# A change to a kernel

A Trainium2 kernel in raw Bass. Each change is traced through the code before it is run; then its result is given, and at the end why.

## The inputs

From the reference program:

~~~python
D_MODEL = 1024
BATCH = 1
SEQ = 512
DEPTH = 2
N_MEM = 256
EPS = 1e-6
SC_WIDTH = D_MODEL // 2
SC_GROUPS = 8
CONV_K = 3
POOL_WIDTH = D_MODEL // 2
POOL_WINDOWS = (2, 4, 8, 16)
POOL_GROUP = POOL_WIDTH // len(POOL_WINDOWS)
EVEN_IN = 3 * SC_WIDTH + POOL_WIDTH
EVEN_MIX = SC_WIDTH + POOL_WIDTH
ML_HEADS = 4
ML_HEAD_DIM = 128
ML_WIDTH = ML_HEADS * ML_HEAD_DIM
ML_CHUNK = 64
MLA_HEADS = 8
QK_NOPE = 64
QK_ROPE = 32
V_DIM = 64
Q_LORA = 384
KV_LORA = 256
MLA_WIDTH = MLA_HEADS * V_DIM
Q_BLOCK = 128
ROPE_THETA = 10000.0
ODD_SIZES = (ML_WIDTH, ML_WIDTH, ML_WIDTH, ML_WIDTH, 2 * ML_HEADS, Q_LORA, KV_LORA, QK_ROPE)
ODD_SPLIT = tuple(int(v) for v in np.cumsum(ODD_SIZES)[:-1])
ODD_IN = sum(ODD_SIZES)
ODD_MIX = ML_WIDTH + MLA_WIDTH
XA_HEADS = 4
XA_HEAD_DIM = 128
XA_WIDTH = XA_HEADS * XA_HEAD_DIM
FFN_HIDDEN = ((8 * D_MODEL + 3 * 256 - 1) // (3 * 256)) * 256
N_EVEN = (DEPTH + 1) // 2
N_ODD = DEPTH // 2
D_MIX = D_MODEL
N_DIRS = 2
DN_HEADS = 4
DN_DK = 128
def setup_inputs(seed=0):
    out = dict(first_inputs(seed))
    for name, value in second_inputs(seed + 1).items():
        if name != "x":
            out[name + "_2"] = value
    return out
def setup_inputs(seed=0):
    import zlib
    import numpy as np
    out = dict(_drawn_inputs(seed))
    spreads = {}
    factors = {'norm_xattn_g': 4.639,
     'mem_norm_g': 3.179,
     'od_q_norm_g': 8.0,
     'od_kv_norm_g': 6.548,
     'ffn1_norm_2': 3.444,
     'dn_norm_2': 19.439,
     'hy_f_freq_2': 8.0,
     'hy_norm_2': 13.217,
     'ffn2_norm_2': 5.882,
     'final_norm_2': 8.42}
    for name, (base, spread) in spreads.items():
        noise = np.random.default_rng([zlib.crc32(name.encode()), seed]).standard_normal(out[name].shape)
        drawn = base * np.exp(spread * noise) if base else spread * noise
        out[name] = __import__('jax').numpy.asarray(drawn.astype(out[name].dtype))
    for name, factor in factors.items():
        out[name] = (out[name] * factor).astype(out[name].dtype)
    return out
~~~

## The kernel

This version passes the check below. Parts that the changes do not touch are left out, as marked.

~~~python
from contextlib import ExitStack
import numpy as np
import concourse.bass as bass
from concourse import mybir
ALU = mybir.AluOpType
ACT = mybir.ActivationFunctionType
AX = mybir.AxisListType
F32 = mybir.dt.float32
F32R = mybir.dt.float32r
P = 128
S = 512
TC = S // P
# ... lines 13 to 22 left out
NEG = -1e30
# ... lines 24 to 28 left out
class Stage:
    def __init__(self, kind, name="", gain="", src="", dest="", out="", chunks=0, n=0, c0=0, d0=0, k0=0,
                 nb=0, kc=0, upb=1, bpu=1, scale=1.0, layer=0, step=0, half=False, whole=False, first=0, hold=False):
# ... lines 32 to 35 left out
        self.out, self.scale = out, scale
# ... lines 37 to 40 left out
        self.layer, self.step = layer, step
# ... lines 42 to 51 left out
def ffn(name, norm, scale):
    return [Stage("norm", gain=norm, src="X", c0=0, d0=0, chunks=KD),
            linear(name + "_gu", KF, KD, out="ffn"),
            linear(name + "_down", D // 256, KF, upb=3, out="resid", scale=scale, src="hid")]
def cross_attention(layer):
    return [Stage("mem", gain=f"mem{layer}", chunks=KD),
# ... lines 58 to 62 left out
            linear(f"xo{layer}", 4, 4, bpu=2, out="resid", scale=1.0, src="h")]
def schedule():
    stages = []
    stages += [Stage("norm", gain="mix0", src="X", c0=0, d0=0, chunks=KD), linear("ev_in", 8, KD, out="even"),
               Stage("even", chunks=8), linear("ev_out", 4, KD, out="resid", scale=1.0, src="h")]
    stages += cross_attention(0) + ffn("ffn0", "ffn0", 1.0)
    stages += [Stage("norm", gain="mix1", src="X", c0=0, d0=0, chunks=KD),
# ... lines 70 to 74 left out
               linear("od_out", 4, KD, out="resid", scale=1.0, src="h", whole=True)]
    stages += cross_attention(1) + ffn("ffn1", "ffn1", 1.0)
    for l in range(2):
        stages += ffn(f"b{l}f1", f"ffn1n{l}", 0.5)
        stages += [Stage("norm", gain=f"mixn{l}", src="X", c0=0, d0=0, chunks=KD),
# ... lines 80 to 92 left out
                   linear(f"b{l}out", 4, KD, out="resid", scale=1.0, src="h", whole=True)]
# ... lines 94 to 305 left out
def const2_columns():
    i = np.arange(P)
    negs = [np.where(i[None, :] < i[:, None], NEG, 0.0), np.where(i[None, :] > i[:, None], NEG, 0.0)]
    slow, fast = np.log(1e-2) / 1.5, np.log(1e-2) / 0.3
    deltas = np.abs(np.linspace(slow, fast, 512, dtype=np.float32)).astype(np.float64)
    parts = {"negs": np.concatenate(negs, 1), "triT": i[:, None] >= i[None, :],
# ... lines 312 to 362 left out
def build(nc, wall, xT, memT, params, consts, pos, poolw, params2, consts2, feats, decays, mats, filters, out):
# ... lines 364 to 369 left out
    with ctx:
# ... lines 371 to 415 left out
        RS = place("RS", [P, S], at=(nc.sbuf_usable_end - 4 * S) // 32 * 32 - 4 * S)
# ... lines 417 to 436 left out
        XS = put("XS", [P, 2, 3, TC])
# ... lines 438 to 447 left out
        MS = place("MS", [P, 3, TC], at=put.at[0] + 4 * 2 * S)
        COS = place("COS", [P, S], at=put.at[0])
        SIN = place("SIN", [P, S], at=put.at[0] + 4 * S)
        RS_OD = VM[:, 0, :]
# ... lines 452 to 468 left out
        ident4 = ident.unsqueeze(1).to_broadcast([P, TC, P])
# ... lines 470 to 476 left out
        ACC = ctx.enter_context(nc.psum_tensor("ACC", [P, 4, S], F32))
        MIX = ctx.enter_context(nc.psum_tensor("MIX", [P, 4, S], F32))
# ... lines 479 to 557 left out
        cv_done = sem("cv_done")
# ... lines 559 to 570 left out
        dn_gb = sem("dn_gb")
# ... lines 572 to 574 left out
        dn_dg = sem("dn_dg")
        dn_dt = sem("dn_dt")
# ... lines 577 to 695 left out
        negs = CON2[:, ccol2["negs"][0]:ccol2["negs"][0] + 2 * P].rearrange("p (d n) -> p d n", d=2)
# ... lines 697 to 704 left out
        DT = put("DT", [P, 4, 2, TC, P])
        G16 = put("G16", [P, TC, 16])
        GT = put("GT", [P, 11, 2, TC, 4])
        GL = put("GL", [P, 7, TC, 8])
# ... lines 709 to 763 left out
        def _(sp):
# ... lines 765 to 780 left out
            for st in stages:
                if st.kind == "delta":
                    L = st.layer
                    for h in range(4):
                        sp.wait_ge(dn_at, 4 * L + h + 1)
                        for b in range(4):
                            rows = slice(32 * b, 32 * b + 32)
                            for d in range(2):
                                sp.dma_start(blocks_in.rearrange("(d b h c) r x -> d b h r c x", d=2, b=4, h=4)[d, b, h],
                                             DT[rows, h, d, :, rows]).then_inc(blocks_sent, 16)
# ... lines 791 to 809 left out
        def _(pool):
# ... lines 811 to 815 left out
            for st in stages:
# ... lines 817 to 823 left out
                if st.kind == "delta":
                    l = st.layer
                    pool.wait_ge(block_done, st.b0)
                    pool.dma_start(FWK[:].rearrange("p a b c d -> p (a b c d)"), mats[:, 0:2048]).then_inc(kf_fwd, 16)
                    pool.wait_ge(kf_grown, 2 * l + 2)
                    pool.memset(BX[:], 0.0)
# ... lines 830 to 841 stand in the diff
                            pool.wait_ge(kf_sp, 4 * l + 2)
                            pool.memset(XIT[:, 1], 0.0).then_inc(dn_zero, 1)
                        pool.wait_ge(kf_ev, 8 * l + n + 1)
                        pool.dma_start(spectra[o, :, fc, 2 * i:2 * i + 2], (SQ, T)[i][:]).then_inc(kf_out[i], 16)
                    pool.wait_ge(kf_fd, 8 * l + 8)
                    for i in range(2):
# ... lines 848 to 856 left out
                if st.kind == "net" and st.step == 0:
# ... lines 858 to 871 left out
                    pool.tensor_tensor(WF[64:P, :, 0, :], WF[64:P, :, 0, :], grow[64:P].unsqueeze(1).to_broadcast([64, 2, S]), ALU.mult)\
# ... lines 873 to 876 left out
        def _(pe):
# ... lines 878 to 983 left out
            def joined_opening(st, norm):
                def products(j, ms, ks):
                    bank, slot = 2 * ((st.b0 + j) % 2), (st.u0 + j) % 2
                    for k in ks:
                        for m in ms:
                            c0 = (2 * k + m) * P
                            last = three(ACC[:, bank + m, :], WH[slot][:, c0:c0 + P], WL[slot][:, c0:c0 + P], HH[:, k, :], HL[:, k, :],
                                         k == 0, k == KD - 1)
                    return last
# ... lines 993 to 995 left out
                products(0, range(2), range(4))
# ... lines 997 to 999 left out
                products(1, [0], range(4))
                late_scale(norm)
                products(1, [1], range(4))
                for c in range(4):
                    pe.wait_ge(h_ready, norm.h0 + c + 1)
                    last = products(0, range(2), [4 + c])
                last.then_inc(unit_done, 1)
                products(1, range(2), range(4, 8)).then_inc(unit_done, 1)
            def cells_opening(st):
                cell = st.hall - 4
                def products(j, ms, ks):
                    bank, slot = 2 * ((st.b0 + j) % 2), (st.u0 + j) % 2
                    for k in ks:
                        for m in ms:
                            c0 = (2 * k + m) * P
                            last = three(ACC[:, bank + m, :], WH[slot][:, c0:c0 + P], WL[slot][:, c0:c0 + P], HH[:, k, :], HL[:, k, :],
                                         k == 4, k == 3)
                    return last
# ... lines 1018 to 1020 left out
                products(0, range(2), [4])
                head_squares(3)
                products(0, range(2), range(5, 8))
                pe.wait_ge(w_lo, st.u0 + 2)
                products(1, [1 - last_sums], range(4, 8))
# ... lines 1026 to 1028 left out
                products(1, [last_sums], range(4, 8))
                for k in range(4):
                    pe.wait_ge(h_ready, cell + k + 1)
                    last = products(0, range(2), [k])
                last.then_inc(unit_done, 1)
                products(1, range(2), range(4)).then_inc(unit_done, 1)
# ... lines 1035 to 1113 left out
            def pe_xattn(st):
# ... lines 1115 to 1124 left out
                def turn(h):
                    pe.wait_ge(xs_probs, o + h + 1)
                    if h >= 1:
                        pe.wait_ge(xs_copied, o + h)
                    for mc in range(MC):
                        for tc in range(TC):
                            mm = pe.transpose(MIX[:, mc, tc * P:tc * P + P],
                                              XP[:, h % 2, tc, mc * P:mc * P + P], ident)
                    mm.then_inc(xs_turned, 1)
# ... lines 1134 to 1144 left out
                turn(0)
                scores(3)
                turn(1)
                output(0)
                turn(2)
                output(1)
                turn(3)
                output(2)
                output(3)
            def pe_prep(st):
# ... lines 1155 to 1171 left out
                if st.step == 5:
# ... lines 1173 to 1176 left out
                    g8 = GL[:, 3]
# ... lines 1178 to 1180 left out
            def pe_delta(st):
                L = st.layer
                g8 = GL[:, 3]
                pe.wait_ge(block_done, st.b0)
                pe.wait_ge(dn_kn, 4 * L + 4)
                def sums_of_g(h):
# ... lines 1187 to 1193 stand in the diff
                                           tri if d == 0 else triT, start=True, stop=True)
                    mm.then_inc(dn_gb, 1)
                def products(h):
                    if h:
                        pe.wait_ge(dn_at, 4 * L + h)
                    for c in range(TC):
                        cs = slice(c * P, c * P + P)
                        mm = pe.matmul(ACC[:, 2 + c // 2, 256 * (c % 2):256 * (c % 2) + 256], DQ[:, 4 + h, cs],
                                       DQ[:, h:h + 5:4, cs], start=True, stop=True)
                    mm.then_inc(dn_kq, 1)
                def turn(h):
                    if h == 0:
                        pe.wait_ge(silu_done, 2 * L + 2)
                    else:
                        pe.wait_ge(dn_kv, 4 * L + h)
                    for c in range(TC):
                        pe.transpose(MIX[:, 0, c * P:c * P + P], DQ[:, 4 + h, c * P:c * P + P], ident)
                        mm = pe.transpose(MIX[:, 1, c * P:c * P + P], DQ[:, 8 + h, c * P:c * P + P], ident)
                    mm.then_inc(dn_tok, 1)
# ... lines 1213 to 1217 left out
                def left(p, a, lev):
# ... lines 1219 to 1226 left out
                    for c in range(TC):
                        for d in range(2):
                            for near, far in joined(d, lev):
                                mm = pe.matmul(ACC[far, 2 * a + d, columns(c, near)], DT[near, h, d, c, far], XI[near, d, TC * h + c, near],
# ... lines 1231 to 1304 left out
                                           stop=(s == TC - 1), skip_group_check=True)
                    if s == TC - 1:
                        mm.then_inc(dn_o, 1)
                def filters_made(o, q):
                    p, kc = q // 2, q % 2
                    bank = (ACC[:, 0:2], MIX[:, 2:4], MIX[:, 0:2], ACC[:, 2:4])[q]
                    if o:
# ... lines 1312 to 1318 stand in the diff
                        pe.wait_ge(dn_at, 4 * L + 4)
                    first = 1 + p + 2 * P * kc
                    for k in range(2):
                        mm = pe.matmul(bank[:, k, :], HD[:, first:first + 2 * P - 1:2], WF[:, o, k, :], start=True, stop=True)
                    mm.then_inc(kf_f, 1)
                def filter_spectrum(o, fc):
# ... lines 1325 to 1338 left out
                sums_of_g(1)
                turn(0)
                products(0)
                sums_of_g(2)
                turn(1)
                products(1)
# ... lines 1345 to 1357 stand in the diff
                pe.wait_ge(kf_fwd, 16 * (L + 1))
                for o in range(2):
                    for fc in range(2):
                        filter_spectrum(o, fc)
                pe.wait_ge(kf_ev, 8 * L + 6)
                keep_clock(ACC[:, 0, :], 12)
# ... lines 1364 to 1505 left out
            def pe_mla(st):
# ... lines 1507 to 1527 left out
                def turn(h):
                    pe.wait_ge(ma_probs, h + 1)
                    if h:
                        pe.wait_ge(ma_copied, 3 * h)
                    for kcs in ((0,), (1, 3), (2,)):
                        if kcs == (2,):
                            pe.wait_ge(ma_copied, 3 * h + 1)
                        for kc in kcs:
                            for tc in range(kc, TC):
                                mm = pe.transpose(causal_turned(kc)[:, (tc - kc) * P:(tc - kc) * P + P], MP[:, tc, kc * P:kc * P + P], ident)
                        mm.then_inc(ma_turned, 1)
# ... lines 1539 to 1550 left out
                turn(0)
                for h in range(1, 8):
                    if h < 7:
                        scores(h + 1)
                    turn(h)
                    output(h - 1)
                output(7)
            def pe_mlstm(st):
                pe.wait_ge(ma_copied, 24)
                pe.wait_ge(ml_acts, 3)
                def head(h):
                    if h:
                        pe.wait_ge(ml_decay, h)
                    pe.matmul(MIX[:, 0, :], ident[64:68, 64 + h:65 + h].to_broadcast([4, P]), FROW, start=True, stop=True)
                    pe.matmul(MIX[:, 1, :], ident[64:68, 64 + h:65 + h].to_broadcast([4, P]), FROW, start=True, stop=False)
# ... lines 1566 to 1573 left out
                def sums(h):
# ... lines 1575 to 1589 left out
                for h in range(3):
                    head(h + 1)
                    sums(h)
# ... lines 1593 to 1595 left out
                sums(3)
# ... lines 1597 to 1617 left out
        def _(act):
# ... lines 1619 to 1627 left out
            def act_linear(st):
                def period(i):
                    for j in in_period(st, i):
# ... lines 1631 to 1677 left out
                        if st.out in ("conv5", "conv3"):
                            act.wait_ge(block_done, b + 1)
                            for m in range(2):
                                ch = i * 4 + (2 * (st.first + j) + m)
                                dst = DEST[st.dest][:, bass.ds(ch, 1), :].rearrange("p a n -> p (a n)")
                                if st.out == "conv5":
                                    a = act.activation(dst, CVT[:, j, m, :], ACT.Copy,
                                                       scale=PAR2[:, bass.ds(ch + (pcol[f"conv5{st.layer}"][0] + 24), 1)])
                                else:
                                    a = act.activation(dst, CVT[:, j, m, :], ACT.Identity,
                                                       scale=PAR2[:, bass.ds(ch + (pcol[f"conv3{st.layer}"][0] + 12), 1)],
                                                       bias=PAR2[:, bass.ds(ch + pcol[f"conv3b{st.layer}"][0], 1)])
# ... lines 1690 to 1704 left out
            def late_hi(st, first, end):
# ... lines 1706 to 1712 left out
                for c in range(first, end):
# ... lines 1714 to 1720 left out
                    act.activation(HH[:, slot_of(st, c), :], X[:, c, :], ACT.Copy, scale=gain_of(st, c)).then_inc(h_hi, 1)
# ... lines 1722 to 1746 left out
            def act_root(st):
                act.wait_ge(sq_used, st.su0 + (1 if st.paired else st.n))
                act.activation(RN[:, 0, :], MIX[:, 0, 0:TC], ACT.Sqrt, bias=EPSC[:], scale=1.0 / (P * st.n)).then_inc(root_ready, 1)
# ... lines 1750 to 1780 left out
            def act_xattn(st):
                o = st.nth * XH
                def exponents(h):
# ... lines 1784 to 1786 left out
                    for tc in range(TC):
                        src = ACC[:, 2 * (h % 2):2 * (h % 2) + 2, :].rearrange("p a (b n) -> p (a b) n", b=2)[:, tc]
                        a = act.activation(XP[:, h % 2, tc, :], src, ACT.Exp, bias=XS[:, h % 2, 0, tc:tc + 1],
                                           scale=float(P) ** -0.5, accum_out=XS[:, h % 2, 1, tc:tc + 1])
# ... lines 1791 to 1810 left out
            def gate_softplus():
                act.wait_ge(ml_gates, 1)
                step(act.activation(GROW, GROW, ACT.Exp, scale=-1.0))
                act.activation(GROW, GROW, ACT.Ln, bias=ONES[64:68, 0:1]).then_inc(ml_acts, 1)
# ... lines 1815 to 1820 left out
            def latent_roots():
                act.wait_ge(sq_used, latent.su0 + 1)
                act.activation(RN[:, 0, :], MIX[:, 0, 0:TC], ACT.Sqrt, bias=EPSC[:], scale=1.0 / (3 * P))
                act.activation(RN[:, 5, :], MIX[:, 0, TC:2 * TC], ACT.Sqrt, bias=EPSC[:], scale=1.0 / (2 * P)).then_inc(root_ready, 1)
# ... lines 1825 to 1834 left out
            def memory_root():
                act.wait_ge(mem_pe, 1)
                act.activation(RN[:, 0, 0:MC], MIX[:, 0, 0:MC], ACT.Sqrt, bias=EPSC[:], scale=1.0 / D).then_inc(mem_act, 1)
            def act_silu_qk(st):
                act.wait_ge(cv_done, 12 * st.nth + 6)
# ... lines 1840 to 1842 left out
            def act_prep(st):
# ... lines 1844 to 1852 left out
                if st.step == 3:
# ... lines 1854 to 1856 left out
                    act.activation(GL[:, 0], G16[:, :, 0:8], ACT.Sigmoid)
                    act.activation(GL[:, 2], GL[:, 1], ACT.Exp, scale=-1.0)
                    act.activation(GL[:, 4, 0, :], PAR2[:, pcol[f"alog{L}"][0]:pcol[f"alog{L}"][0] + 8], ACT.Exp).then_inc(dn_ge, 1)
                    act.wait_ge(dn_ge, 4 * L + 2)
                    act.activation(GL[:, 6], GL[:, 0], ACT.Ln)
                    act.activation(GL[:, 5], GL[:, 2], ACT.Ln, bias=ONES[:, 0:1]).then_inc(dn_ge, 1)
# ... lines 1863 to 1867 left out
                if st.step == 5:
                    act.wait_ge(dn_gc, 2 * L + 2)
                    for k in range(3):
                        a = act.activation(GT[:, 3 + k], GT[:, k], ACT.Exp)
                    a.then_inc(dn_ge, 1)
            def act_delta(st):
                L = st.layer
                act.wait_ge(block_done, st.b0)
                EG = GT[:, 3]
# ... lines 1877 to 1884 stand in the diff
                    act.activation(T[:, h % 2, :], sums[:, 1, :], ACT.Exp).then_inc(dn_e1, 1)
                def copy_tokens(h):
                    o = 4 * L + h
                    act.wait_ge(dn_tok, o + 1)
                    act.wait_ge(dn_kq, o + 1)
                    act.activation(DQ[:, 4 + h:9 + h:4, :], MIX[:, 0:2, :], ACT.Copy).then_inc(dn_kv, 1)
                def grown_keys(p, a):
# ... lines 1892 to 1896 left out
                    for d in range(2):
                        for c in range(TC):
                            k = act.activation(KG[:, a, d, c, :], DQ[:, 4 + h, c * P:c * P + P], ACT.Copy, scale=EG[:, d, c, h:h + 1])
# ... lines 1900 to 1903 left out
                def copy_keys(p, a):
                    act.wait_ge(dn_uw, 4 * L + 2 * p + a + 1)
                    act.activation(WT[:, 2 * p + a].rearrange("p d c n -> p d (c n)"), ACC[:, 2 * a:2 * a + 2, :], ACT.Copy,
                                   scale=-1.0).then_inc(dn_wt, 1)
# ... lines 1908 to 2015 left out
            def key_roped():
                act.wait_ge(rope_done, 1)
                act.activation(KM[64:96, :, :], SQ[0:32, 0, :].unsqueeze(1).to_broadcast([32, 8, S]), ACT.Copy).then_inc(rope_act, 1)
# ... lines 2019 to 2023 left out
            def act_mla(st):
                act.wait_ge(ml_columns, 1)
                act.activation(LA[:].rearrange("p a b -> p (a b)"), MIX[:, 3, 0:16], ACT.Copy)
                act.activation(LN0[:], MIX[:, 3, 16:32], ACT.Exp).then_inc(ml_acts, 1)
                for h in range(8):
# ... lines 2029 to 2035 left out
                    for tc in (1, 3, 2, 0):
                        a = act.activation(MP[:, tc, 0:P * (tc + 1)], causal_scores(h)[tc], ACT.Exp, bias=MS[:, 0, tc:tc + 1],
                                           scale=96.0 ** -0.5, accum_out=MS[:, 1, tc:tc + 1])
# ... lines 2039 to 2055 left out
            def act_mlstm(st):
                act.wait_ge(ml_acts, 3)
                for h in range(4):
# ... lines 2059 to 2061 left out
                    for kc in range(TC):
                        a, n = COFF[kc], S - kc * P
                        d = act.activation(LE[:, a:a + P], MIX[:, 1, kc * P:kc * P + P], ACT.Exp, bias=LA[:, kc, h:h + 1])
                        if n > P:
                            act.activation(LE[:, a + P:a + n], MIX[:, 0, (kc + 1) * P:S], ACT.Exp, bias=LA[:, kc, h:h + 1])
# ... lines 2067 to 2093 left out
        def _(v):
            step = Steps(v, dve_step)
            fin = Steps(v, fin_step)
            def split_lo(n, add, i, st=None):
                v.wait_ge(w_hi, n + add + 1)
                cols = unit_columns(n, add, st)
                v.tensor_tensor(WL[n % 2][:, 0:cols], RAW[n % 2][:, 0:cols], WH[n % 2][:, 0:cols], ALU.subtract).then_inc(w_lo, 1)
            def dve_linear(st):
                per = {"ffn": 2, "even": 7, "conv5": 14, "conv3": 6}.get(st.out, 0)
                n0 = step.n + st.opens
                scale = RS_OD if st.name[:3] == "od_" else RS[:]
                scale2 = scale.unsqueeze(1).to_broadcast([P, 2, S])
# ... lines 2106 to 2115 left out
                def period(i):
                    if not (st.opens and isinstance(i, int) and i == 0) and not unrolled(st):
                        step.n = i * per + n0
                    for j in in_period(st, i):
# ... lines 2120 to 2143 left out
                        if st.opens and isinstance(i, int) and i == j == 0:
                            split_lo(st.u0 + 2, 0, i)
                            v.wait_ge(scale_ready, st.norm.nrm + 1)
                            step(v.tensor_copy(scale, MIX[:, 1, :]))
                        two = ACC[:, 2 * pair:2 * pair + 2, :]
                        off = i * (2 * st.bpu) + (j + (st.first if st.out == "fm" else 0))
                        if st.out in ("conv5", "conv3"):
# ... lines 2151 to 2158 left out
                            for k in taps:
                                for m in range(2):
# ... lines 2161 to 2167 left out
                                    if k == taps[-1] and m == 1:
                                        tap.then_inc(cv_done, 1)
                                    else:
                                        step(tap)
                            v.wait_ge(cv_done, cv)
                        elif st.out == "fm" and st.half and isinstance(off, int) and off == st.nb - 1:
                            v.tensor_tensor(DEST[st.dest][:, 2 * off, :], two[:, 0, :], scale, ALU.mult).then_inc(block_done, 1)
# ... lines 2175 to 2191 left out
                        elif st.out == "tm" and st.scaled:
                            v.tensor_tensor(DEST[st.dest][:, :, bass.ds(off * 256, 256)],
                                            two.rearrange("p a (b n) -> p (a b) n", b=2),
                                            RN[:, 4, :].unsqueeze(2).to_broadcast([P, TC, 256]), ALU.mult).then_inc(block_done, 1)
# ... lines 2196 to 2203 left out
                        elif st.out == "resid":
                            x2 = X[:, bass.ds(off * 2, 2), :]
                            v.scalar_tensor_tensor(x2, two, st.scale, x2, ALU.mult, ALU.add).then_inc(block_done, 1)
# ... lines 2207 to 2213 left out
                        elif st.out == "ffn":
                            f = i * 2 + (st.ffn * KF + j)
                            v.tensor_tensor(SG[:], two[:, 0, :], scale, ALU.mult).then_inc(gate_ready, 1)
                            if not (isinstance(i, int) and f < 2):
                                v.wait_ge(hid_ready, f - 1)
                            v.tensor_tensor(T[:, j, :], two[:, 1, :], scale, ALU.mult).then_inc(block_done, 1)
# ... lines 2220 to 2224 left out
                            v.tensor_tensor(HIDL[:, bass.ds(off, 1), :], T[:, j:j + 1, :], HIDH[:, bass.ds(off, 1), :],
                                            ALU.subtract).then_inc(hid_ready, 1)
# ... lines 2227 to 2229 left out
                        elif st.out == "even" and j == 0:
                            v.wait_ge(ev_gc, i + 1)
                            v.tensor_tensor(EV_U[:], two[:, 1, :], scale, ALU.mult).then_inc(block_done, 1)
                            v.wait_ge(block_done, b + 1)
                            step(v.tensor_tensor(EV_U[:], EV_U[:], EV_GC[:], ALU.mult))
                            step(v.tensor_tensor(EV_U[:], EV_U[:], scale, ALU.mult))
# ... lines 2236 to 2239 left out
                            if i == 3:
                                v.wait_ge(mem_pe, 2)
                                v.tensor_tensor(MEM[:], MEM[:], MIX[:, 1, 0:M_MEM].unsqueeze(1).to_broadcast([P, KD, M_MEM]), ALU.mult)\
                                    .then_inc(mem_dve, 1)
                                v.wait_ge(mem_dve, 3)
                        elif st.out == "even":
                            ya, one = EV_YA[:, bass.ds(i, 1), :], scale.unsqueeze(1)
                            step(v.tensor_tensor(ya, two[:, 0:1, :], one, ALU.mult))
                            step(v.tensor_tensor(ya, ya, EV_CV[:].unsqueeze(1), ALU.mult))
# ... lines 2249 to 2260 left out
            def chunks(h0, n, produce, dests, width=S):
                for c in range(n + 1):
# ... lines 2263 to 2266 left out
                    if c:
                        v.wait_ge(h_hi, h0 + c)
                        v.tensor_tensor(HL[:, dests[c - 1], 0:width], T[:, (h0 + c - 1) % 2, 0:width],
                                        HH[:, dests[c - 1], 0:width], ALU.subtract).then_inc(h_ready, 1)
# ... lines 2271 to 2286 left out
            def dve_diag(st):
# ... lines 2288 to 2302 left out
                v.tensor_tensor(DIAG.rearrange("p (a b) -> p a b", a=TC), ident4,
                                total.unsqueeze(2).to_broadcast([P, TC, P]), ALU.mult).then_inc(diag_ready, 1)
# ... lines 2305 to 2307 left out
            def late_chunks(st, first, end):
                for c in range(first, end):
                    if st.b0 == 0 and c == 2:
                        v.wait_ge(w_hi, 1)
                        v.tensor_tensor(WL[0][:, 8 * P:], RAW[0][:, 8 * P:], WH[0][:, 8 * P:], ALU.subtract).then_inc(w_lo, 1)
# ... lines 2313 to 2315 left out
                    v.scalar_tensor_tensor(HL[:, slot_of(st, c), :], X[:, c, :], gain_of(st, c), HH[:, slot_of(st, c), :], ALU.mult, ALU.subtract)\
# ... lines 2317 to 2322 left out
            def fused_scales():
# ... lines 2324 to 2326 left out
                v.tensor_tensor(T[:, 1, :].rearrange("p (a b) -> p a b", a=TC), ident4,
                                RN[:, 4, :].unsqueeze(2).to_broadcast([P, TC, P]), ALU.mult)
# ... lines 2329 to 2363 left out
            def pooled_values(at):
# ... lines 2365 to 2373 left out
                step(v.scalar_tensor_tensor(EV_PD[:, at, 16:S], src[:, 16:S], 1.0 / w, EV_XB[:, at, 16:S], ALU.mult, ALU.subtract))
                step(v.tensor_tensor(EV_PD[:, at, 0:16], src[:, 0:16], CON[:, cnt0:cnt0 + 16], ALU.mult))
                v.tensor_tensor(EV_PD[:, at, 0:16], EV_PD[:, at, 0:16], EV_XB[:, at, 0:16], ALU.subtract).then_inc(pooled, 1)
            def gate_inputs():
                bias = pcol["gbias"][0]
                v.wait_ge(sq_used, latent.su0 + 1)
                step(v.tensor_scalar(FROW, FROW, PAR[64:68, bias:bias + 1], None, ALU.add))
                v.scalar_tensor_tensor(GROW, FROW, -1.0, FROW, ALU.mult, ALU.max).then_inc(ml_gates, 1)
                v.tensor_scalar(IROW, OZ[32:36, 5, :], PAR[32:36, bias:bias + 1], None, ALU.add)
            def gate_rows():
                v.wait_ge(ml_acts, 1)
                step(v.scalar_tensor_tensor(FROW, FROW, 0.0, GROW, ALU.min, ALU.subtract))
                step(v.tensor_tensor_scan(GROW, FROW, FROW, 0.0, ALU.add, ALU.min))
                step(v.tensor_tensor(IROW, IROW, GROW, ALU.subtract))
                step(v.tensor_tensor_scan(FROW, IROW, IROW, 0.0, ALU.max, ALU.max))
                step(v.scalar_tensor_tensor(GROW, GROW, -1.0, FROW, ALU.mult, ALU.subtract))
# ... lines 2390 to 2395 left out
            def latent_diagonals():
                v.wait_ge(root_ready, latent.nrm + 1)
                v.wait_ge(sq_added, latent.sa0 + 1)
                for part, root in ((0, 0), (1, 5)):
                    inverse_root(MIX[:, 0, TC * part:TC * part + TC], RN[:, root, :], TC, P * (3 - part))
                    d = v.tensor_tensor(T[:, part, :].rearrange("p (a b) -> p a b", a=TC), ident4,
                                        RN[:, 4, :].unsqueeze(2).to_broadcast([P, TC, P]), ALU.mult)
# ... lines 2403 to 2411 left out
            def dve_latent(st):
                for c in range(5):
                    v.wait_ge(h_hi, st.h0 + c + 1)
                    v.tensor_tensor(HL[:, c, :], OZ[:, c, :], HH[:, c, :], ALU.subtract).then_inc(h_ready, 1)
                v.tensor_copy(RN[:, 5, 0:1], EPSC[:]).then_inc(t_ready, 5)
            def memory_diagonal():
                v.wait_ge(mem_act, 2)
                inverse_root(MIX[:, 0, 0:MC], RN[:, 0, 0:MC], MC, D)
                v.tensor_tensor(DIAG[:, 0:M_MEM].rearrange("p (a b) -> p a b", a=MC), ident4[:, 0:MC],
                                RN[:, 4, 0:MC].unsqueeze(2).to_broadcast([P, MC, P]), ALU.mult).then_inc(mem_dve, 1)
            def dve_even(st):
                v.wait_ge(block_done, st.b0)
                def lo(c):
                    v.wait_ge(h_hi, st.h0 + c + 1)
                    src = EV_YA[:, c, :] if c < 4 else T[:, (st.h0 + c) % 2, :]
                    v.tensor_tensor(HL[:, c, :], src, HH[:, c, :], ALU.subtract).then_inc(h_ready, 1)
# ... lines 2428 to 2442 left out
            def dve_xattn(st):
# ... lines 2444 to 2452 left out
                def probs(h):
                    v.wait_ge(xs_exp, o + h + 1)
                    step(v.reciprocal(XS[:, h % 2, 2, :], XS[:, h % 2, 1, :]))
                    v.tensor_tensor(XP[:, h % 2], XP[:, h % 2], XS[:, h % 2, 2, :].unsqueeze(2).to_broadcast([P, TC, M_MEM]),
# ... lines 2457 to 2461 left out
                def lo(c):
                    v.wait_ge(h_hi, st.h0 + c + 1)
                    v.tensor_tensor(HL[:, c, :], T[:, (st.h0 + c) % 2, :], HH[:, c, :], ALU.subtract).then_inc(h_ready, 1)
# ... lines 2465 to 2479 left out
            def dve_rope(st):
# ... lines 2481 to 2484 left out
                for dst, quarter in [((2, 0.0), (3, 0.25))[st.step]]:
                    step(v.tensor_scalar(ANG[:, 1, :], ANG[:, 0, :], TURN, quarter, ALU.mult, ALU.add))
                    step(v.tensor_scalar(ANG[:, 1, :], ANG[:, 1, :], ROUND, None, ALU.add))
                    step(v.tensor_scalar(ANG[:, 1, :], ANG[:, 1, :], ROUND, None, ALU.subtract))
# ... lines 2489 to 2506 left out
            def dve_mla(st):
# ... lines 2508 to 2525 left out
                def pair_lo(c):
                    v.wait_ge(h_hi, st.h0 + c + 1)
                    v.tensor_tensor(HL[:, 4 + c, :], T[:, (st.h0 + c) % 2, :], HH[:, 4 + c, :], ALU.subtract).then_inc(h_ready, 1)
# ... lines 2529 to 2540 left out
            def dve_mlstm(st):
                v4 = lambda ap: ap.rearrange("p (a b) -> p a b", a=TC)
                v.wait_ge(ml_acts, 3)
                def statistics(part, heads):
                    v.wait_ge(ml_ssq, heads[-1] + 1)
                    cols = lambda k: cell_columns(k, heads)
                    sums = head_sums(heads[0])
                    den = sums[:, 0:16].rearrange("p (h c) -> p c h", c=TC)[:, :, heads[0]:heads[-1] + 1]
                    ssq = sums[:, 256:272].rearrange("p (h c) -> p c h", c=TC)[:, :, heads[0]:heads[-1] + 1]
# ... lines 2550 to 2559 left out
                def diagonal(h):
# ... lines 2561 to 2563 left out
                    v.tensor_tensor(LE[:, 512 * (h % 2):512 * (h % 2) + 512].rearrange("p (a b) -> p a b", a=TC), ident4,
                                    col.to_broadcast([P, TC, P]), ALU.mult).then_inc(ml_diag, 1)
# ... lines 2566 to 2593 left out
            def out_head(st, h):
# ... lines 2595 to 2599 left out
                v.tensor_tensor(HL[:, h, :], T[:, (st.h0 + h) % 2, :], HH[:, h, :], ALU.subtract).then_inc(h_ready, 1)
            def dve_prep(st):
                L = st.layer
                al = G16[:, :, 8:16]
                if st.step == 2:
# ... lines 2605 to 2608 left out
                    dtb = PAR2[:, pcol[f"dtb{L}"][0]:pcol[f"dtb{L}"][0] + 8].unsqueeze(1).to_broadcast([P, TC, 8])
                    step(v.tensor_tensor(G16[:, :, 8:16], G16[:, :, 8:16], dtb, ALU.add))
                    v.scalar_tensor_tensor(GL[:, 1], al, -1.0, al, ALU.mult, ALU.max).then_inc(dn_gv, 1)
                if st.step == 3:
# ... lines 2613 to 2615 left out
                    for h in range(4):
                        v.tensor_tensor(KN[h].rearrange("p (a b) -> p a b", a=TC), ident4,
                                        RQ[:, 4, 16 + 4 * h:20 + 4 * h].unsqueeze(2).to_broadcast([P, TC, P]), ALU.mult)\
                            .then_inc(dn_diag, 1)
                if st.step == 4:
                    v.wait_ge(dn_gv, 2 * L + 1)
                    v.wait_ge(dn_ge, 4 * L + 3)
                    step(v.scalar_tensor_tensor(GL[:, 3], al, 0.0, GL[:, 5], ALU.max, ALU.add))
                    v.scalar_tensor_tensor(GL[:, 3], GL[:, 3], -1.0, GL[:, 4, 0, :].unsqueeze(1).to_broadcast([P, TC, 8]),
# ... lines 2625 to 2628 left out
                if st.step == 5:
                    v.wait_ge(dn_scale, 8 * L + 4)
                    v.tensor_tensor(DQ[:, 7, :], DQ[:, 7, :], MIX[:, 0, :], ALU.mult).then_inc(dn_kn, 1)
                    v.wait_ge(dn_gc, 2 * L + 1)
                    dch = lambda ap: ap.rearrange("p c (d h) -> p d c h", d=2)
                    gsum = dch(MIX[:, 3, 96:128].rearrange("p (c g) -> p c g", c=TC))
                    for d in range(2):
                        step(v.tensor_copy(GT[:, 0, d], MIX[:, 3, 64 + 16 * d:80 + 16 * d].rearrange("p (c h) -> p c h", c=TC)))
                        step(v.tensor_copy(GT[:, 2, d], gsum[:, d]))
# ... lines 2638 to 2660 stand in the diff
                def decayed_filters(o, q):
                    bank = (ACC[:, 0:2], MIX[:, 2:4], MIX[:, 0:2], ACC[:, 2:4])[q]
                    v.wait_ge(kf_f, 8 * L + 4 * o + q + 1)
                    if o == 0:
                        v.tensor_tensor(FS0[:, :, q, :], bank, DEC[:, q:q + 1, :].to_broadcast([P, 2, S]), ALU.mult).then_inc(kf_fd, 1)
                    else:
                        v.tensor_tensor(FS1[:, q, :], bank[:, 0, :], DEC[:, q, :], ALU.mult)
                        v.tensor_tensor((FS1A, FS1B)[q // 2][:, q % 2, :], bank[:, 1, :], DEC[:, q, :], ALU.mult).then_inc(kf_fd, 1)
                def solve_blocks():
# ... lines 2670 to 2672 left out
                    for j in range(31):
                        m, n = 31 - j, j + 1
                        tmp = BT[:, 0:m * n].rearrange("p (m n) -> p m n", m=m)
                        step(v.tensor_tensor(tmp, BA[:, j + 1:32, j:j + 1].to_broadcast([P, m, n]),
                                             BX[:, j:j + 1, 0:n].to_broadcast([P, m, n]), ALU.mult))
                        done = v.tensor_tensor(BX[:, j + 1:32, 0:n], BX[:, j + 1:32, 0:n], tmp, ALU.subtract)
# ... lines 2679 to 2711 left out
                spread = lambda k, p, s: GT[:, k, :, s, 2 * p:2 * p + 2].unsqueeze(3).to_broadcast([P, 2, 2, P])
# ... lines 2713 to 2719 left out
                def next_state(p, s):
                    if s:
                        step(v.tensor_tensor(pairs(STE), pairs(ST[:, (s - 1) % 2]), spread(10, p, s), ALU.mult))
                    v.wait_ge(dn_upd, 6 * L + 3 * p + s + 1)
                    up = MIX[:, 1, :].rearrange("p (b n) -> p b n", b=4)
                    if s == 0:
                        v.tensor_copy(ST[:, 0], up).then_inc(dn_s, 1)
# ... lines 2727 to 2738 stand in the diff
                step(v.tensor_copy(GT[:, 10, 1], EL[:, 1, ::-1]))
                v.wait_ge(side_landed, filters_in(L))
                for q in range(4):
                    decayed_filters(0, q)
                for q in range(4):
                    decayed_filters(1, q)
# ... lines 2745 to 2765 left out
                def norm_sums(p, sums):
                    w = slice(8 * p, 8 * p + 8)
                    v.wait_ge(dn_ssq, 5 * L + 3 + 2 * p)
                    step(v.tensor_tensor(WO[:, 3, w], WO[:, 3, w], sums, ALU.mult))
                    v.tensor_scalar(WO[:, 0, w], WO[:, 3, w], 1.0 / P, EPS, ALU.mult, ALU.add).then_inc(dn_var, 1)
                def norm_scale(p):
# ... lines 2772 to 2776 left out
                    for h in (2 * p, 2 * p + 1):
                        v.tensor_tensor(DQ[:, h, :].rearrange("p (c n) -> p c n", c=TC), ident4,
                                        WO[:, 4, 4 * h:4 * h + 4].unsqueeze(2).to_broadcast([P, TC, P]), ALU.mult).then_inc(dn_diag, 1)
                def gated(h, scale):
                    v.wait_ge(dn_scale, 8 * L + 4 + h + 1)
                    o = DQ[:, 8 + h, :]
                    step(v.scalar_tensor_tensor(o, o, par(f"dnn{L}"), scale, ALU.mult, ALU.mult))
                    v.tensor_tensor(o, o, DZ[:, h, :], ALU.mult).then_inc(t_ready, 1)
                def low(h):
                    v.wait_ge(h_hi, st.h0 + h + 1)
                    v.tensor_tensor(HL[:, h, :], DQ[:, 8 + h, :], HH[:, h, :], ALU.subtract).then_inc(h_ready, 1)
# ... lines 2788 to 2814 left out
            def filter_differences(o, fc):
                return v.tensor_tensor(KS[:, fc, 1:4:2, :], KR[o][:, fc, 0:4:2, :], KR[o][:, fc, 1:4:2, :], ALU.subtract)
            def dve_net(st):
# ... lines 2818 to 2825 left out
                step(v.tensor_scalar(b, b, ROUND, None, ALU.subtract))
# ... lines 2827 to 2830 left out
            def dve_hyena(st):
                L = st.layer
                def combine(n, fc):
# ... lines 2834 to 2837 left out
                    v.tensor_tensor(ZS[:, fc, 1:4:2, :], bank[:, 0:4:2, :], T[:], ALU.subtract).then_inc(hy_spd, 1)
                    v.wait_ge(hy_spd, 2 * n + fc + 1)
                def multiply(n, fc):
                    for half in range(2):
# ... lines 2842 to 2846 left out
                        step(v.tensor_tensor(y[:, 0:2], pt[:, 0:2], pt[:, 2:4], ALU.subtract))
# ... lines 2848 to 2850 left out
                        v.tensor_tensor(z[:, 2:4], y[:, 0:4:2], y[:, 1:4:2], ALU.subtract).then_inc(hy_a, 1)
# ... lines 2852 to 2883 left out
            v.tensor_tensor(WL[0][:, 0:8 * P], RAW[0][:, 0:8 * P], WH[0][:, 0:8 * P], ALU.subtract).then_inc(half_lo, 1)
# ... lines 2885 to 2915 left out
~~~

## The check

Each version is built for the chip and then run in the instruction-level simulator with its race detector on. The run must end, and the outputs must be finite and agree with the reference within bounds. A version can fail by a data race, a semaphore race, a deadlock, NaN or inf, wrong values, a read of memory that it has not written, or a refusal by the build. The simulator fills memory that was never written with NaN and refuses most reads of bytes that still belong to an earlier tile.

## Change 1, to the kernel above

~~~diff
--- before.py
+++ after.py
@@ -830,12 +830,25 @@
                     pool.memset(XI[:, 0], 0.0).then_inc(dn_zero, 1)
                     pool.wait_ge(dn_zero, 3 * l + 1)
                     pool.memset(BX[:].rearrange("p r x -> p (r x)")[:, 0:1024:33], 1.0).then_inc(dn_zero, 1)
-                    for h in range(4):
+                    def masked(h):
+                        pool.wait_ge(dn_dt, 4 * l + h + 1)
+                        pool.affine_select(DT[:, h, 0], DT[:, h, 0], [[0, TC], [1, P]], ALU.is_ge, 0.0, base=0, channel_multiplier=-1)
+                        m = pool.affine_select(DT[:, h, 1], DT[:, h, 1], [[0, TC], [-1, P]], ALU.is_ge, 0.0, base=0, channel_multiplier=1)
+                        m.then_inc(dn_dg, 1)
+                    def decayed_queries(h):
                         pool.wait_ge(dn_e1, 4 * l + h + 1)
                         pool.tensor_tensor(E1[:, h, :], E1[:, h, :], DQ[:, h, :], ALU.mult).then_inc(dn_qe, 1)
                         pool.wait_ge(dn_kq, 4 * l + h + 1)
                         pool.wait_ge(dn_qe, 8 * l + 2 * h + 1)
                         pool.tensor_tensor(DQ[:, h, :], DQ[:, h, :], T[:, h % 2, :], ALU.mult).then_inc(dn_qe, 1)
+                    masked(0)
+                    masked(1)
+                    decayed_queries(0)
+                    masked(2)
+                    decayed_queries(1)
+                    masked(3)
+                    decayed_queries(2)
+                    decayed_queries(3)
                     for n in range(8):
                         o, fc, i = n // 4, n // 2 % 2, n % 2
                         if n == 4:
@@ -1187,7 +1200,6 @@
                     to = ACC[:, 0:2] if h % 2 == 0 else MIX[:, 2:4]
                     if h >= 2:
                         pe.wait_ge(dn_e1, 4 * L + h - 1)
-                        pe.wait_ge(dn_dg, 4 * L + h - 1)
                     for d in range(2):
                         for c in range(TC):
                             mm = pe.matmul(to[:, d, c * P:c * P + P], g8[:, c, 4 * d + h:4 * d + h + 1].to_broadcast([P, P]),
@@ -1312,7 +1324,6 @@
                         pe.wait_ge(kf_fd, 8 * L + q + 1)
                     elif q < 2:
                         pe.wait_ge(dn_e1, 4 * L + 3 + q)
-                        pe.wait_ge(dn_dg, 4 * L + 3 + q)
                     elif q == 2:
                         pe.wait_ge(dn_kv, 4 * L + 4)
                     else:
@@ -1345,13 +1356,12 @@
                 sums_of_g(3)
                 turn(2)
                 products(2)
+                turn(3)
+                products(3)
                 pe.wait_ge(hy_sin, 3 * L + 3)
                 pe.wait_ge(hy_zero, L + 1)
                 pe.wait_ge(kf_grown, 2 * L + 2)
-                filters_made(0, 0)
-                turn(3)
-                products(3)
-                for q in (1, 2, 3):
+                for q in range(4):
                     filters_made(0, q)
                 for q in range(4):
                     filters_made(1, q)
@@ -1877,8 +1887,13 @@
                 def decays(h):
                     o = 4 * L + h
                     sums = ACC[:, 0:2] if h % 2 == 0 else MIX[:, 2:4]
-                    act.wait_ge(dn_dg, o + 1)
-                    act.activation(DT[:, h], DT[:, h], ACT.Exp).then_inc(dn_dt, 1)
+                    act.wait_ge(dn_gb, o + 1)
+                    if h == 1:
+                        act.wait_ge(cv_done, 12 * L + 12)
+                    for d in range(2):
+                        for c in range(TC):
+                            e = act.activation(DT[:, h, d, c, :], sums[:, d, c * P:c * P + P], ACT.Exp, bias=GT[:, 8, d, c, h:h + 1])
+                    e.then_inc(dn_dt, 1)
                     if h >= 2:
                         act.wait_ge(dn_qe, 2 * (o - 1))
                     act.activation(E1[:, h, :], sums[:, 0, :], ACT.Exp)
@@ -2638,23 +2653,16 @@
                         step(v.tensor_copy(GT[:, 6, d], dch(GL[:, 0])[:, d]))
                     step(v.tensor_tensor(GT[:, 1], GT[:, 2], GT[:, 0], ALU.subtract))
                     for d in range(2):
-                        a = v.tensor_tensor(GT[:, 8, d], GT[:, 0, d], dch(GL[:, 6])[:, d], ALU.subtract)
+                        a = v.tensor_tensor(GT[:, 8, d], dch(GL[:, 6])[:, d], GT[:, 0, d], ALU.subtract)
                     a.then_inc(dn_gc, 1)
             def dve_delta(st):
                 L = st.layer
                 v.wait_ge(dn_gc, 2 * L + 2)
                 v.wait_ge(dn_ge, 4 * L + 4)
-                GB, ELG, EL, BETA = GT[:, 8], GT[:, 4], GT[:, 5], GT[:, 6]
-                over = lambda tab, h: tab[:, :, :, h:h + 1].to_broadcast([P, 2, TC, P])
-                both = lambda ap: ap.rearrange("p d (c n) -> p d c n", c=TC)
+                ELG, EL, BETA = GT[:, 4], GT[:, 5], GT[:, 6]
                 kq = ACC[:, 2:4, :].rearrange("p a (b s n) -> p (a b) s n", b=2, s=2)
-                def differences(h):
-                    sums = ACC[:, 0:2, :] if h % 2 == 0 else MIX[:, 2:4, :]
-                    v.wait_ge(dn_gb, 4 * L + h + 1)
-                    step(v.tensor_tensor(DT[:, h], both(sums), over(GB, h), ALU.subtract))
-                    v.tensor_tensor(DT[:, h], DT[:, h], negs.unsqueeze(2).to_broadcast([P, 2, TC, P]), ALU.min).then_inc(dn_dg, 1)
                 def matrices(h):
-                    v.wait_ge(dn_dt, 4 * L + h + 1)
+                    v.wait_ge(dn_dg, 4 * L + h + 1)
                     v.wait_ge(dn_kq, 4 * L + h + 1)
                     step(v.tensor_tensor(AT[:, h], DT[:, h], kq[:, :, 0, :].unsqueeze(1).to_broadcast([P, 2, TC, P]), ALU.mult))
                     v.tensor_tensor(DT[:, h], DT[:, h], kq[:, :, 1, :].unsqueeze(1).to_broadcast([P, 2, TC, P]), ALU.mult).then_inc(dn_at, 1)
@@ -2727,12 +2735,8 @@
                     else:
                         v.tensor_tensor(ST[:, s % 2], STE, up, ALU.add).then_inc(dn_s, 1)
                     v.wait_ge(dn_s, 6 * L + 3 * p + s + 1)
-                differences(0)
-                differences(1)
                 for h in range(4):
                     matrices(h)
-                    if h < 2:
-                        differences(h + 2)
                 v.tensor_tensor(GT[:, 9, 0], BETA[:, 0], ELG[:, 0], ALU.mult)
                 v.tensor_tensor(GT[:, 9, 1], BETA[:, 1, ::-1], ELG[:, 1, ::-1], ALU.mult)
                 v.tensor_copy(GT[:, 10, 0], EL[:, 0])
~~~

### Trace

1. The hunks in order.
- Pool, delta stage: new `masked(h)` waits `dn_dt`, runs two `affine_select` on `DT[:, h, d]`, increments `dn_dg`; interleaved with the old loop body, now `decayed_queries`.
- PE `sums_of_g`: drops the `dn_dg` wait before rewriting `ACC[:, 0:2]` or `MIX[:, 2:4]`.
- PE `filters_made`: drops the `dn_dg` wait for q < 2.
- PE order: `turn(3)`, `products(3)` move before the three waits and `filters_made(0, 0)`.
- ACT `decays`: waits `dn_gb`, adds `cv_done` at h == 1, writes `DT` by eight Exp from PSUM with bias `GT[:, 8, d, c, h]`.
- DVE prep: `GT[:, 8]` changes sign.
- DVE delta: `differences` removed; `matrices` waits `dn_dg`.

2. Counts. `dn_dt` and `dn_dg` each still rise by one per head, four per layer, each from one engine. `4 * l + h + 1` gives 1..4 in layer 0 and 5..8 in layer 1. `dn_qe` rises twice per head in head order; ACT's `2 * (o - 1)` is 2 at h = 2, 4 at h = 3, and 10 at L = 1, h = 2, the second increment of head 0 there. The counts agree.

3. Is there a cycle? Pool runs m0, m1, q0, m2, q1, m3, q2, q3. In `decays(2)` the `dn_dt` increment precedes the `dn_qe` wait for 2, which q0 supplies after `dn_e1` 1 and `dn_kq` 1. m2 needs `dn_dt` 3, hence `dn_gb` 3, from `sums_of_g(2)`, which waits `dn_e1` 1. `products(1)` waits `dn_at` 1, from `matrices(0)`, which of Pool's steps needs only m0. q1 needs `dn_kq` 2 and follows m2. `sums_of_g(3)` needs `dn_e1` 2. `products(2)` needs `dn_at` 2, hence m1. `products(3)` needs `dn_at` 3, hence m2. `decays(3)` waits `dn_qe` 4, from q1. ACT's call order of `decays` and `copy_tokens` is left out. On the printed lines no cycle forms, and the earlier `turn(3)` only needs `dn_kv` 3.

4. PSUM reuse. With `differences` gone, ACT is the only reader of `sums`. `sums_of_g(2)` waits `dn_e1` 1, incremented by the last ACT read of head 0. The Trainium skill, PSUM — Partial Sum Buffer, gives the ScalarE queue as strict FIFO, and the increment fires on that instruction's completion. `filters_made` q = 0 and q = 1 wait `dn_e1` 4L+3 and 4L+4, the readers of `ACC[:, 0:2]` and `MIX[:, 2:4]`. Those waits replace the dropped ones. ACT's PSUM reads follow `dn_gb`, placed on the last matmul.

5. Who orders the bias? `GT[:, 8]` is written by DVE in prep step 5, followed by `a.then_inc(dn_gc, 1)`. ACT's prep step 5 has `act.wait_ge(dn_gc, 2 * L + 2)` before `act_delta`. That wait closes the moved read.

6. `DT` handoffs. ACT writes, `dn_dt` releases Pool, `dn_dg` releases DVE, `dn_at` releases SP. The two selects write disjoint halves d = 0 and d = 1, and the increment sits on the second. Each Q7 core keeps its own 16 partitions, so no core reads another's output. The chain is ordered. The first write of `DT` moved from DVE to ACT. `DT` is placed by `put` and may share bytes with the convolution buffers. The `cv_done` wait for 12L+12 stands at h == 1 only, so head 0 rests on `block_done` at `st.b0`. The placement lines are left out and decide nothing here.

7. Legality. `affine_select` acts on SBUF only. The pattern `[[0, TC], [1, P]]` matches shape [128, 4, 128]. The bias is a [128, 1] fp32 slice. The Trainium skill does not say more of this instruction.

8. Values on kept entries. The old form was exp(min(sums − (G − ln β), negs)), with G = `GT[:, 0]` and `GL[:, 6]` = ln β. The new bias is ln β − G, so the exponent is G_n − G_p + ln β_p in both. For d = 0, `negs` is NEG where n < p; the select keeps n − p ≥ 0. For d = 1, NEG where n > p; the select keeps p − n ≥ 0. The masks match, diagonal included. On kept entries the exponent is a sum of non-positive g plus ln of a sigmoid, so the dropped clamp at 0 changes nothing.

9. Values on masked entries. The old code replaced these with −1e30 before Exp. The new code evaluates Exp first, on all 128 × 128 entries, and masks later on Pool. `GL[:, 3]` is −softplus(a + dtb) × exp(alog), so g ≤ 0 and G falls along the chunk. For d = 0 and n < p, G_n − G_p is the sum of |g| from n+1 to p, which is positive. At p = 127, n = 0 it spans 127 tokens. For d = 1 the mirror corner does the same. fp32 exp overflows above about 88.7, so a mean |g| above about 0.70 per token writes inf into `DT`.

10. Is that reached? The draws of `alog` and `dtb` are left out, so the size cannot be computed. No listed factor names either. The condition is softplus × exp(alog) > 0.70 on average, for any one of 8 head-directions × 4 chunks × 2 layers. Near a zero argument softplus is ln 2 = 0.69, so a rate just above 1 is enough. With a very negative `dtb`, such as softplus 0.02, a rate near 35 would be needed. With 16 head-direction rates and 4 chunks each, one crossing is likelier than none. The Trainium skill, ScalarE: Activation LUTs, describes range handling in the activation tables; it does not state what the simulator does with an overflowing Exp.

11. Does the inf propagate? If `affine_select` substitutes the fill 0.0 rather than multiplying, `matrices` sees finite values after `dn_dg`, and the outputs match. The inf still exists in `DT` between the ACT write and the Pool select: ACT produces it and Pool reads it as an operand. The check counts NaN or inf on the way as a failure.

12. Weighing. Counts, cycles, PSUM reuse and the bias read all close on quoted waits. The kept values equal the old ones. The removed `min` with `negs` was the only bound on the exponent above the triangle, and its loss does not depend on schedule. An overflow in `decays` would come at the first head whose decay sum passes 88.7, before any later effect. A race on head 0's `DT` write ranks lower, since it rests on unseen placement. A pass needs small decay rates or tolerance of a transient inf. The forecast is inf on the way, from the unmasked Exp.

Verdict before the run: it produces NaN or inf (chance of passing: 42 in 100).

### Result

The version produced NaN or inf.

~~~text
NonfiniteError: dt.float32@MIX_set+1024:[[2048, 128], [1, 128]]_acted has 1063 nonfinite elements, 6.488037109375%
~~~

## Trying a fix

Step 9 found this. `MIX_set+1024`, 128 by 128, is `MIX[:, 2, 0:P]`, `d = 0`, `c = 0` of an odd head; 1063 of 16384 entries overflow. `decays` must bound the exponent before Exp. Relu of its negative equals the lost `min` at 0, so `GT[:, 8]` changes sign.

~~~diff
--- before.py
+++ after.py
@@ -832,5 +832,5 @@
                     pool.memset(BX[:].rearrange("p r x -> p (r x)")[:, 0:1024:33], 1.0).then_inc(dn_zero, 1)
                     def masked(h):
-                        pool.wait_ge(dn_dt, 4 * l + h + 1)
+                        pool.wait_ge(dn_dt, 8 * l + 2 * h + 2)
                         pool.affine_select(DT[:, h, 0], DT[:, h, 0], [[0, TC], [1, P]], ALU.is_ge, 0.0, base=0, channel_multiplier=-1)
                         m = pool.affine_select(DT[:, h, 1], DT[:, h, 1], [[0, TC], [-1, P]], ALU.is_ge, 0.0, base=0, channel_multiplier=1)
@@ -1893,6 +1893,8 @@
                     for d in range(2):
                         for c in range(TC):
-                            e = act.activation(DT[:, h, d, c, :], sums[:, d, c * P:c * P + P], ACT.Exp, bias=GT[:, 8, d, c, h:h + 1])
+                            e = act.activation(DT[:, h, d, c, :], sums[:, d, c * P:c * P + P], ACT.Relu, scale=-1.0, bias=GT[:, 8, d, c, h:h + 1])
                     e.then_inc(dn_dt, 1)
+                    act.wait_ge(dn_dt, 2 * o + 1)
+                    act.activation(DT[:, h], DT[:, h], ACT.Exp, scale=-1.0).then_inc(dn_dt, 1)
                     if h >= 2:
                         act.wait_ge(dn_qe, 2 * (o - 1))
@@ -2654,5 +2656,5 @@
                     step(v.tensor_tensor(GT[:, 1], GT[:, 2], GT[:, 0], ALU.subtract))
                     for d in range(2):
-                        a = v.tensor_tensor(GT[:, 8, d], dch(GL[:, 6])[:, d], GT[:, 0, d], ALU.subtract)
+                        a = v.tensor_tensor(GT[:, 8, d], GT[:, 0, d], dch(GL[:, 6])[:, d], ALU.subtract)
                     a.then_inc(dn_gc, 1)
             def dve_delta(st):
~~~

Relu makes every entry of `DT` non-negative, so Exp with scale -1 stays between 0 and 1, and kept entries match the old `min` at 0. `dn_dt` now rises twice per head; Pool waits for the even count and ACT for its own odd one. The remaining risks are a left-out user of `dn_dt`, the behaviour of `affine_select`, and a placement race on the `DT` of head 0. A pass is likelier than not. Chance of passing: 77 in 100.

The patched version passed the check.

The run confirms that the bounded exponent passes, with Pool's masks still after Exp; the patched version was not run on a chip. The patch cures the fault. Relu of the negated exponent is the negative of the lost `min` at 0, not the `min` itself; the `scale=-1.0` of the Exp restores the sign. The subtraction and the mask stay off DVE, as the change intended. It gives up the single Exp pass in `decays`: each head now takes a second ACT pass behind a self-wait on `dn_dt`. The three hunks were tested together, none of them alone.

## Why change 1 failed

The deciding rule comes from the message: a nonfinite activation result stops the run, whatever masks it later. Before the change, `ALU.min` with `negs` set the entries beyond the triangle to −1e30 and held the kept ones to at most 0, and only then did Exp run.

The failing version was not run on a chip. The outputs there would be unharmed if `affine_select` substitutes its 0.0 fill.

The trace in hindsight. Steps 9 and 12 decided it. Step 9's words "a mean |g| above about 0.70 per token writes inf" drop step 8's ln β_p ≤ 0. For that corner the bound is (88.7 − ln β_p)/127, and step 10's condition "> 0.70 on average" and step 12's "passes 88.7" have the same omission.

Step 10 guessed at left-out draws. The message settles that the overflow is reached, and that the run stops at the activation result itself, which settles step 10's doubt about the simulator. Pool's select never reads that inf there, so step 11's question whether `affine_select` substitutes its fill stays open.

Steps 3 and 6 rested on left-out lines. The patched version keeps the same waits in front of head 0's `DT` write, and the race detector did not object there; on the chip this is not run.

To carry over. When a change moves a triangular mask from before an Exp to after it, bound the exponent on the masked entries, where a difference of cumulative decays turns positive. Check that something before the Exp, such as a clamp to at most 0, still keeps every exponent below overflow.
